# Two transformer layers with attention, gated mixing and SiLU feed-forward blocks

A Trainium2 kernel in raw Bass, and a series of changes to it. Each change is traced through the code, then its result is given.

The kernel runs eight matmul phases listed in `PHASES`, four for each of two layers, over 256 tokens of width 2048. The sync engine streams weight tiles into the four-slot `raw` ring; the scalar engine copies each half into `w_hi`, the vector engine writes the remainder into `w_lo`, and the tensor engine accumulates three products per tile in the PSUM tensor `acc`. The vector and scalar engines do the work between matmuls (norms, attention, gating, residual sums), delayed by two halves through `tails`, and transposes go through the shared PSUM tensor `turn`. The residual stream lives in `x_sb`; in phases 1, 3 and 5 a new sum is first put into `fresh(ph)` and then copied back. Counting semaphores such as `products_done`, `x_added`, `squared`, `kept`, `turned`, `act_took` and `dve_took` order the engines against each other and, in many places, one engine's accesses to its own earlier output.

## The inputs

The reference program's inputs, by name, type and shape:

~~~text
x: float32 [1, 256, 2048]
mixer_norm_w: float32 [2, 2048]
ffn_norm_w: float32 [2, 2048]
w_ffn_gate: float32 [2, 2048, 5632]
w_ffn_up: float32 [2, 2048, 5632]
w_ffn_down: float32 [2, 5632, 2048]
hyb_w_in: float32 [1, 2048, 3584]
hyb_q_norm_w: float32 [1, 64]
hyb_k_norm_w: float32 [1, 64]
hyb_sinks: float32 [1, 16]
hyb_gate_norm_w: float32 [1, 8, 128]
hyb_w_spatial: float32 [1, 8, 128, 128]
hyb_b_spatial: float32 [1, 8, 128]
hyb_w_out: float32 [1, 2048, 2048]
sb_w_qkv: float32 [1, 2048, 6144]
sb_w_out: float32 [1, 2048, 2048]
~~~

## The kernel

This version passes the check below. Parts that the changes do not touch are left out, as marked.

~~~python
from contextlib import ExitStack
import numpy as np
import concourse.bass as bass
import concourse.mybir as mybir
from concourse.alu_op_type import AluOpType as ALU
F32 = mybir.dt.float32
F32R = mybir.dt.float32r
ACTF = mybir.ActivationFunctionType
AX = mybir.AxisListType
P = 128
SEQ = 256
D = 2048
TT = SEQ // P
KT = D // P
CH = 512
FFN = 5632
FK = FFN // P
EPS = 1e-6
A_DIM, A_HEADS, A_KV = 64, 16, 4
A_PER = A_HEADS // A_KV
A_W, A_KVW = A_HEADS * A_DIM, A_KV * A_DIM
CHUNK = 64
B_GROUPS, B_DIM = 8, 128
B_W = B_GROUPS * B_DIM
C_DIM, C_HEADS = 128, 16
GRP = CH // P
IN_W = A_W + 2 * A_KVW + 2 * B_W
FULL = [4] * (KT // 4)
DOWN = [4] * 10 + [2, 2]
PHASES = [
    ("in", 1, 7, FULL), ("out", 4, 1, FULL), ("up", FFN // CH, 2, FULL), ("down", D // CH, 1, DOWN),
    ("qkv", 4, 3, FULL), ("out", 4, 1, FULL), ("up", FFN // CH, 2, FULL), ("down", D // CH, 1, DOWN),
]
RING = 4
class Phase:
    def __init__(self, n, unit0, chunk0, turn0):
        self.name, self.count, self.chunks, self.unit_tiles = PHASES[n]
        self.layer = 0 if n < 4 else 1
        self.units = self.chunks * len(self.unit_tiles)
        self.slots = 2 * self.units
        self.per_chunk = 2 * len(self.unit_tiles)
        self.unit0, self.half0, self.chunk0, self.turn0 = unit0, 2 * unit0, chunk0, turn0
        self.turns = {"in": 23, "out": 1, "up": 1, "down": 1 if n < 7 else 0, "qkv": 4}[self.name]
    def half(self, i, s):
        return self.half0 + i * self.slots + s
    def chunk(self, i, c):
        return self.chunk0 + i * self.chunks + c
    def last_half(self, i, c):
        return self.half(i, (c + 1) * self.per_chunk - 1)
    def turn(self, i, k=0):
        return self.turn0 + i * self.turns + k
    def tiles(self, s):
        q = s % self.per_chunk
        n = self.unit_tiles[q // 2] // 2
        return sum(self.unit_tiles[: q // 2]) + (q % 2) * n, n
def make_phases():
    out, unit0, chunk0, turn0 = [], 0, 0, 0
    for n in range(len(PHASES)):
        ph = Phase(n, unit0, chunk0, turn0)
        out.append(ph)
        unit0 += ph.count * ph.units
        if ph.name not in ("out", "down"):
            chunk0 += ph.count * ph.chunks
        turn0 += ph.count * ph.turns
    return out
PH = make_phases()
BLOCKS = 2 * A_KV
BLOCK0 = 22
IN_END = PH[0].slots
def block_start(n):
    return BLOCK0 + 4 * n
IN_TURNS = sorted(
    [(12, "k"), (21, "q0"), (29, "q1"), (44, "gate0"), (48, "mix0"), (IN_END, "gate1"), (IN_END + 4, "mix1")]
    + [(block_start(n) + 4, f"p{n}") for n in range(BLOCKS)]
    + [(block_start(n) + 5, f"o{n}") for n in range(BLOCKS)]
)
IN_TURN = {name: k for k, (_, name) in enumerate(IN_TURNS)}
ROOT = {name: n for n, name in enumerate(["x", "k", "q0", "q1", "g0", "g1", "ffn0", "mix1", "ffn1"])}
SLOPES = [float(np.float32(2.0 ** (-8.0 * (h + 1) / A_HEADS))) for h in range(A_HEADS)]
def roots_per(name):
    return {"x": TT, "k": TT * A_KV, "q0": TT * 8, "q1": TT * 8, "g0": TT * GRP, "g1": TT * GRP}.get(name, TT)
def tails(n, i, first, s, ahead):
    ph, t = PH[n], s - ahead
    out = []
    if not first:
        out.append((ph, i - 1, t + ph.slots))
    elif n:
        out.append((PH[n - 1], PH[n - 1].count - 1, t + PH[n - 1].slots))
    if t >= 0:
        out.append((ph, i, t))
    return out
RESIDUAL = {1: (0, 1, "ffn0"), 3: (1, 2, "mix1"), 5: (2, 3, "ffn1"), 7: (3, None, None)}
def diagonal(ap):
    return ap.rearrange("p (b k) -> p b k", b=3)[:, 0:3:2, :]
def build(nc, x, xT, normw, w_gate, w_up, w_down, w_in, qkw, sinks, gnw, ws, bs, w_out0, w_qkv, w_out1,
          ident, dist, tri, strict, out):
    es = ExitStack()
    with es:
        def sem(name):
            return es.enter_context(nc.semaphore(name))
        def sb(name, shape, dt=F32, ctx=None):
            return (ctx or es).enter_context(nc.sbuf_tensor(name, shape, dt))
        x_sb = sb("x_sb", [P, TT, D])
        xT_hi = sb("xT_hi", [P, KT, SEQ], F32R)
        xT_lo = sb("xT_lo", [P, KT, SEQ], F32R)
        raw = sb("raw", [P, RING, 4, CH])
        w_hi = sb("w_hi", [P, RING, 2, CH], F32R)
        w_lo = sb("w_lo", [P, RING, 2, CH], F32R)
        ident_sb = sb("ident_sb", [P, P])
        tri_sb = sb("tri_sb", [P, P])
# ... lines 111 to 160 left out
        acc = es.enter_context(nc.psum_tensor("acc", [P, 2, TT, CH], F32))
        turn = es.enter_context(nc.psum_tensor("turn", [P, 2 * CH], F32))
        zb = es.enter_context(nc.psum_tensor("zb", [P, 2 * CH], F32))
# ... lines 164 to 195 left out
        SMALL = [(ident_sb[:], ident), (tri_sb[:], tri), (strict_sb[:], strict), (dist_sb[:], dist),
                 (sinks_sb[:], sinks), (bs_sb[:], bs), (qkw_sb[:, 0:2], qkw), (gnw_sb[:], gnw),
                 (wsT[0:CHUNK], ws[0:CHUNK]), (wsT[CHUNK:P, :, CHUNK:P], ws[CHUNK:P, :, CHUNK:P])]
        def f32(ap):
            return ap.bitcast(F32)
        def lhs(ph):
            if ph.name == "out":
                return (m0_hi, m0_lo) if ph.layer == 0 else (m1_hi, m1_lo)
            return (hT_hi, hT_lo) if ph.name == "down" else (xT_hi, xT_lo)
        def fresh(ph):
            return hid if ph.name == "down" else (kv, qk1)[ph.layer]
        u_col, g_col = A_W + 2 * A_KVW, A_W + 2 * A_KVW + B_W
        IN_COLS = [A_W, 0, CH, g_col, u_col, g_col + CH, u_col + CH]
        def weights(ph, i, c):
            if ph.name == "in":
                return w_in, IN_COLS[c]
            if ph.name == "out":
                return (w_out0, w_out1)[ph.layer], i * CH
            if ph.name == "up":
                return (w_gate, w_up)[c][ph.layer], i * CH
            if ph.name == "down":
                return w_down[ph.layer], i * CH
            return w_qkv, i * CH + c * C_HEADS * C_DIM
        def acc_pair(ph, c):
            return c % 2
        block = es.enter_context(nc.Block())
        @block.sync
        def _(sp):
            for n, ph in enumerate(PH):
                def unit(i, u):
                    c, k = u // len(ph.unit_tiles), u % len(ph.unit_tiles)
                    nk, k0 = ph.unit_tiles[k], sum(ph.unit_tiles[:k])
                    w, col = weights(ph, i, c)
                    src = w.rearrange("(k p) n -> p k n", p=P)[:, k0:k0 + nk, bass.ds(col, CH)]
                    if n or u >= RING:
                        sp.wait_ge(lo_ready, 2 * (ph.unit0 + i * ph.units + u - RING) + 2)
                    sp.dma_start(raw[:, u % RING, 0:nk, :], src).then_inc(raw_landed[u % RING], 16)
                for u in range(ph.units):
                    if n == 0 and u < 4:
                        sp.dma_start(xT_raw[:, 4 * u:4 * u + 4, :], xT[:, 4 * u:4 * u + 4, :]).then_inc(xt_landed[u], 16)
                    unit(0, u)
                if ph.count > 1:
                    with sp.Fori(1, ph.count) as i:
                        for u in range(ph.units):
                            unit(i, u)
        @block.gpsimd
        def _(pool):
            nc.gpsimd.memset(wsT[CHUNK:P, :, 0:CHUNK], 0.0).then_inc(cleared, 1)
            pool.wait_ge(cleared, 1)
            nc.gpsimd.memset(ones_sb[:], 1.0).then_inc(cleared, 1)
            for dst, src in SMALL:
                pool.dma_start(dst, src).then_inc(small_landed, 16)
            last = PH[-1]
            base = 2 * D // CH * 3
            def store(i):
                pool.wait_ge(x_added, base + 2 * i + 2)
                pool.dma_start(out.rearrange("(t p) d -> p t d", p=P)[:, :, bass.ds(i * CH, CH)],
                               x_sb[:, :, bass.ds(i * CH, CH)]).then_inc(stored, 16)
            for i in range(last.count):
                store(i)
            pool.wait_ge(stored, 16 * last.count)
        @block.scalar
        def _(act):
            act.dma_start(normw_sb[:], normw).then_inc(nw_landed, 16)
            act.dma_start(x_sb[:], x.rearrange("(t p) d -> p t d", p=P)).then_inc(x_landed, 16)
            def half(ph, i, s):
                if ph is PH[0] and s < 8 and s % 2 == 0:
                    q = s // 2
                    act.wait_ge(xt_landed[q], 16)
                    if q == 0:
                        act.wait_ge(nw_landed, 16)
                    for k in range(4 * q, 4 * q + 4):
                        ins = nc.scalar.activation(xT_hi[:, k, :], xT_raw[:, k, :], ACTF.Copy, scale=normw_sb[:, 0, k:k + 1])
                    ins.then_inc(xt_hi, 1)
                u = s // 2
                _, nk = ph.tiles(s)
                if s % 2 == 0:
                    act.wait_ge(raw_landed[u % RING], 16 * (ph.unit0 // RING + i * (ph.units // RING) + u // RING + 1))
                if ph is not PH[0] or s >= RING:
                    act.wait_ge(products_done, 2 * (ph.half(i, s) - RING) + 2)
                k = (s % 2) * nk
                nc.scalar.activation(w_hi[:, s % RING, 0:nk, :], raw[:, u % RING, k:k + nk, :], ACTF.Copy).then_inc(hi_ready, 1)
            def take_hi(K, dst, src, scale=None):
                act.wait_ge(turned, K + 1)
                for n, (d, s) in enumerate(zip(dst, src)):
                    if scale is None:
                        ins = nc.scalar.activation(d, s, ACTF.Copy)
                    else:
                        ins = nc.scalar.activation(d, s, ACTF.Copy, scale=scale[n])
                ins.then_inc(act_took, 1)
            def take_root(name):
                r, n = ROOT[name], roots_per(name)
                act.wait_ge(root_var, r + 1)
                nc.scalar.activation(log[:, 0:n], var[:, 0:n], ACTF.Ln).then_inc(root_log, 1)
                act.wait_ge(root_log, r + 1)
                nc.scalar.activation(root[:, 0:n], log[:, 0:n], ACTF.Exp, scale=-0.5).then_inc(root_y, 1)
            def residual(ph, i, t):
                before, row, name = RESIDUAL[PH.index(ph)]
                if row is None:
                    return
                if t == ph.slots:
                    for tt in range(TT):
                        act.wait_ge(x_added, 2 * (before * (D // CH) + i) + tt + 1)
                        nc.scalar.activation(zb[:, tt * CH:(tt + 1) * CH], fresh(ph)[:, tt, :], ACTF.Square,
                                             accum_out=squares[:, tt, bass.ds(i, 1)]).then_inc(squared, 1)
                if t == ph.slots + 1:
                    take_hi(ph.turn(i), [xT_hi[:, bass.ds(i * 4 + k, 1), :] for k in range(4)],
                            [turn[:, k * SEQ:(k + 1) * SEQ] for k in range(4)],
                            [normw_sb[:, row, bass.ds(i * 4 + k, 1)] for k in range(4)])
                if t == ph.slots + 2:
                    nc.scalar.activation(x_sb[:, :, bass.ds(i * CH, CH)], fresh(ph)[:, :, :], ACTF.Copy).then_inc(kept, 1)
                    if isinstance(i, int) and i == ph.count - 1:
                        take_root(name)
            def in_work(t):
                ph = PH[0]
                if t in (2, 3):
                    if t == 2:
                        act.wait_ge(x_landed, 16)
                    else:
                        act.wait_ge(squared, 1)
                    nc.scalar.activation(qT[:, :, :].rearrange("p h t -> p (h t)"), x_sb[:, t - 2, :], ACTF.Square,
                                         accum_out=squares[:, t - 2, 0:1]).then_inc(squared, 1)
                if t == 4:
                    take_root("x")
                if t == 9:
                    act.wait_ge(acc_read, 2)
                    nc.scalar.activation(sq[:, :, 0:A_KVW], kv[:, :, 0:A_KVW], ACTF.Square).then_inc(a_squared, 1)
                    take_root("k")
                if t == 10:
                    for tt in range(TT):
                        src = kv[:, tt, A_KVW:].rearrange("p (h o d) -> p h o d", h=A_KV, o=1)
                        for o in range(2):
                            ins = nc.scalar.activation(v2[:, tt, :, o, :], src[:, :, 0, :], ACTF.Copy)
                    ins.then_inc(v_ready, 1)
                if t == 12:
                    take_hi(ph.turn(0, IN_TURN["k"]), [kT[:, 0:2, :].rearrange("p h t -> p (h t)")], [turn[:, 0:CH]], [qkw_sb[:, 1:2]])
                for b in range(2):
                    if t == 17 + 8 * b:
                        act.wait_ge(acc_read, 2 * (b + 1) + 2)
                        nc.scalar.activation(sq[:, :, :], qs[:, :, :], ACTF.Square).then_inc(a_squared, 1)
                    if t == 18 + 8 * b:
                        take_root(f"q{b}")
                    if t == 21 + 8 * b:
                        act.wait_ge(scale_ready, 1)
                        take_hi(ph.turn(0, IN_TURN[f"q{b}"]), [qT[:, 4 * b:4 * b + 2, :].rearrange("p h t -> p (h t)")],
                                [turn[:, 0:CH]], [qkw_sb[:, 2:3]])
                for b in range(2):
                    o = 16 * b
                    if t == 33 + o:
                        act.wait_ge(acc_read, 2 * (3 + 2 * b) + 2)
                        nc.scalar.activation(gs[:, :, :], gs[:, :, :], ACTF.Gelu_apprx_tanh).then_inc(g_gelu, 1)
                    if t == 34 + o:
                        act.wait_ge(g_gelu, b + 1)
                        nc.scalar.activation(sq[:, :, :], gs[:, :, :], ACTF.Square).then_inc(a_squared, 1)
                    if t == 35 + o:
                        take_root(f"g{b}")
                    if t == 41 + o:
                        act.wait_ge(acc_read, 2 * (4 + 2 * b) + 2)
                        nc.scalar.activation(us[:, :, :], us[:, :, :], ACTF.Gelu_apprx_tanh).then_inc(u_gelu, 1)
                    if t == (44, 58)[b]:
                        K = ph.turn(0, IN_TURN[f"gate{b}"])
                        act.wait_ge(turned, K + 1)
                        for g in range(GRP):
                            ins = nc.scalar.activation(sq[:, 1, g * P:(g + 1) * P], turn[:, CH + g * P:CH + (g + 1) * P],
# ... lines 360 to 364 left out
                for n in range(BLOCKS):
                    s, g, T = block_start(n), n // 2, n % 2
                    W = P * (T + 1)
                    if t == s + 2:
                        act.wait_ge(top_ready, n + 1)
                        for j in range(A_PER):
                            a = att[:, n % 2, j * W:(j + 1) * W]
                            nc.scalar.activation(a, a, ACTF.Exp, bias=neg_top[:, j:j + 1], accum_out=sums[:, j:j + 1])
                        nc.scalar.activation(sink_e[:, :], sink_e[:, :], ACTF.Exp).then_inc(exp_done, 1)
                    if t == s + 4:
                        w = CH if T else CH // 2
# ... lines 376 to 381 left out
            def up_work(ph, i, t):
                if t == 9:
                    act.wait_ge(acc_read, 2 * ph.chunk(i, 0) + 2)
                    nc.scalar.activation(hid[:, :, :], hid[:, :, :], ACTF.Silu).then_inc(silu_done, 1)
                if t == ph.slots + 1:
                    take_hi(ph.turn(i), [hT_hi[:, bass.ds(4 * i, 4), :]], [turn[:, :].rearrange("p (k t) -> p k t", k=4)])
            def qkv_work(ph, g, t):
# ... lines 389 to 393 left out
                for p in range(2):
                    n = 2 * g + p
                    if t == 18 + p:
                        act.wait_ge(z_done, n + 1)
                        nc.scalar.activation(zs[:, p], zv, ACTF.Copy).then_inc(z_copied, 1)
                    if t == 19 + 2 * p:
                        act.wait_ge(z_copied, n + 1)
                        nc.scalar.activation(work[:, p], zs[:, p], ACTF.Abs).then_inc(z_abs, 1)
                    if t == 20 + p:
                        act.wait_ge(z_abs, n + 1)
                        nc.scalar.activation(work[:, p], work[:, p], ACTF.Exp, scale=-1.0).then_inc(z_exp, 1)
                    if t == 20 + 2 * p:
                        act.wait_ge(z_exp, n + 1)
                        nc.scalar.activation(work[:, p], work[:, p], ACTF.Ln, bias=1.0).then_inc(z_log, 1)
                    if t == 23 + 2 * p:
                        act.wait_ge(diff_ready, n + 1)
                        nc.scalar.activation(work[:, p], work[:, p], ACTF.Exp).then_inc(w_exp, 1)
                    if t == 25 + 2 * p:
                        take_hi(ph.turn(g, 2 + p), [m1_hi[:, bass.ds(4 * g + 2 * p, 2), :]],
                                [turn[:, 0:CH].rearrange("p (h t) -> p h t", h=2)])
            def between(ph, i, t):
                if ph.name == "in":
                    in_work(t)
                elif ph.name == "up":
                    up_work(ph, i, t)
                elif ph.name == "qkv":
                    qkv_work(ph, i, t)
                else:
                    residual(ph, i, t)
            act.wait_ge(small_landed, 16 * len(SMALL))
            for n, ph in enumerate(PH):
                def iteration(i, first):
                    for s in range(ph.slots):
                        half(ph, i, s)
                        for work_of in tails(n, i, first, s, 2):
                            between(*work_of)
                iteration(0, True)
                if ph.count > 1:
                    with act.Fori(1, ph.count) as i:
                        iteration(i, False)
        @block.vector
        def _(dve):
            links = [0]
            def link(ins):
                links[0] += 1
                ins.then_inc(dve_chain, 1)
                dve.wait_ge(dve_chain, links[0])
            def half(ph, i, s):
                if ph is PH[0] and s < 8 and s % 2 == 0:
                    q = s // 2
                    dve.wait_ge(xt_hi, q + 1)
                    for k in range(4 * q, 4 * q + 4):
                        ins = nc.vector.scalar_tensor_tensor(out=xT_lo[:, k, :], in0=xT_raw[:, k, :], scalar=normw_sb[:, 0, k:k + 1],
                                                             in1=f32(xT_hi[:, k, :]), op0=ALU.mult, op1=ALU.subtract)
                    ins.then_inc(xt_lo, 1)
                _, nk = ph.tiles(s)
                k = (s % 2) * nk
                dve.wait_ge(hi_ready, ph.half(i, s) + 1)
                nc.vector.tensor_tensor(w_lo[:, s % RING, 0:nk, :], raw[:, (s // 2) % RING, k:k + nk, :],
                                        f32(w_hi[:, s % RING, 0:nk, :]), ALU.subtract).then_inc(lo_ready, 1)
            def evacuate(ph, i, c, dst, const=None):
                for tt in range(TT):
                    dve.wait_ge(products_done, 2 * ph.last_half(i, c) + tt + 1)
                    if const is None:
                        ins = nc.vector.tensor_scalar(dst[:, tt, :], acc[:, acc_pair(ph, c), tt, :], rstd[:, tt:tt + 1], None, ALU.mult)
                    else:
                        ins = nc.vector.tensor_scalar(dst[:, tt, :], acc[:, acc_pair(ph, c), tt, :], rstd[:, tt:tt + 1], const,
                                                      ALU.mult, ALU.mult)
                    ins.then_inc(acc_read, 1)
            def give_var(name, sums_in, width):
                n = roots_per(name)
                if sums_in is not None:
                    shape = sums_in.shape
                    dst = var[:, 0:n]
                    if len(shape) == 4:
                        dst = dst.rearrange("p (t h) -> p t h", t=shape[1])
                    link(nc.vector.tensor_reduce(dst, sums_in, AX.X, ALU.add))
                nc.vector.tensor_scalar(var[:, 0:n], var[:, 0:n], 1.0 / width, EPS, ALU.mult, ALU.add).then_inc(root_var, 1)
            def refine(name, dst=None):
                n = roots_per(name)
                y, v, w = root[:, 0:n], var[:, 0:n], step[:, 0:n]
                dve.wait_ge(root_y, ROOT[name] + 1)
                link(nc.vector.tensor_tensor(w, v, y, ALU.mult))
                link(nc.vector.tensor_tensor(w, w, y, ALU.mult))
                link(nc.vector.tensor_scalar(w, w, -0.5, 1.5, ALU.mult, ALU.add))
                link(nc.vector.tensor_tensor(y if dst is None else dst, y, w, ALU.mult))
            def take_lo(K, dst, src, hi, scale=None):
                dve.wait_ge(act_took, K + 1)
                for n, (d, s, h) in enumerate(zip(dst, src, hi)):
                    if scale is None:
                        ins = nc.vector.tensor_tensor(d, s, f32(h), ALU.subtract)
                    else:
                        ins = nc.vector.scalar_tensor_tensor(out=d, in0=s, scalar=scale[n], in1=f32(h), op0=ALU.mult, op1=ALU.subtract)
                ins.then_inc(dve_took, 1)
            def take(K, dst, src, scale=None):
                dve.wait_ge(turned, K + 1)
                if scale is None:
                    nc.vector.tensor_copy(dst, src).then_inc(dve_took, 1)
                else:
                    nc.vector.tensor_scalar(dst, src, scale, None, ALU.mult).then_inc(dve_took, 1)
            def residual(ph, i, t):
                before, row, name = RESIDUAL[PH.index(ph)]
                if t == ph.slots:
                    if before:
                        dve.wait_ge(kept, 4 * before + (i if row is not None else 0))
                    elif not (isinstance(i, int) and i == 0):
                        dve.wait_ge(kept, i)
                    for tt in range(TT):
                        dve.wait_ge(products_done, 2 * ph.last_half(i, 0) + tt + 1)
                        xs = x_sb[:, tt, bass.ds(i * CH, CH)]
                        dst = xs if row is None else fresh(ph)[:, tt, :]
                        nc.vector.tensor_tensor(dst, acc[:, 0, tt, :], xs, ALU.add).then_inc(x_added, 1)
                if row is None:
                    return
                if t == ph.slots + 1:
                    take_lo(ph.turn(i), [xT_lo[:, bass.ds(i * 4 + k, 1), :] for k in range(4)],
                            [turn[:, k * SEQ:(k + 1) * SEQ] for k in range(4)],
                            [xT_hi[:, bass.ds(i * 4 + k, 1), :] for k in range(4)],
                            [normw_sb[:, row, bass.ds(i * 4 + k, 1)] for k in range(4)])
                if isinstance(i, int) and i == ph.count - 1:
                    if t == ph.slots + 2:
                        dve.wait_ge(squared, TT + 2 * (before + 1) * (D // CH))
                        give_var(name, squares[:, :, :], D)
                    if t == ph.slots + 3:
                        refine(name, rstd[:, :])
            def in_work(t):
                ph = PH[0]
                if t == 4:
                    dve.wait_ge(squared, TT)
                    give_var("x", squares[:, :, 0:1], D)
                if t == 5:
                    refine("x", rstd[:, :])
                if t == 8:
                    evacuate(ph, 0, 0, kv)
                if t == 9:
                    dve.wait_ge(a_squared, 1)
                    give_var("k", sq[:, :, 0:A_KVW].rearrange("p t (h d) -> p t h d", h=A_KV), A_DIM)
                if t == 10:
                    refine("k")
                if t == 11:
                    for tt in range(TT):
                        for o in range(2):
                            ins = nc.vector.tensor_tensor(
                                k2[:, tt, :, o, :], kv[:, tt, 0:A_KVW].rearrange("p (h d) -> p h d", h=A_KV),
                                root[:, tt * A_KV:(tt + 1) * A_KV].unsqueeze(2).to_broadcast([P, A_KV, A_DIM]), ALU.mult)
                    ins.then_inc(k_ready, 1)
                if t == 12:
                    take(ph.turn(0, IN_TURN["k"]), kT[:, 2:4, :].rearrange("p h t -> p (h t)"), turn[:, CH:2 * CH], qkw_sb[:, 1:2])
                for b in range(2):
                    o = 8 * b
                    if t == 16 + o:
                        dve.wait_ge(v_ready, 1)
                        evacuate(ph, 0, 1 + b, qs)
                    if t == 18 + o:
# ... lines 548 to 551 left out
                    if t == 20 + o:
                        q = qs[:, :, :].rearrange("p t (h d) -> p (t h) d", d=A_DIM)
                        nc.vector.tensor_tensor(q, q, root[:, 0:16].unsqueeze(2).to_broadcast([P, 16, A_DIM]),
                                                ALU.mult).then_inc(q_ready, 1)
                    if t == 21 + o:
                        take(ph.turn(0, IN_TURN[f"q{b}"]), qT[:, 4 * b + 2:4 * b + 4, :].rearrange("p h t -> p (h t)"),
                             turn[:, CH:2 * CH], qkw_sb[:, 2:3])
                for b in range(2):
# ... lines 560 to 587 left out
                    if t == (45, 59)[b]:
                        dve.wait_ge(act_took, ph.turn(0, IN_TURN[f"gate{b}"]) + 1)
                        nc.vector.tensor_tensor(us[:, 1, :], us[:, 1, :], sq[:, 1, :], ALU.mult).then_inc(mix_ready, 1)
                    if t == (48, 60)[b]:
                        k = 8 + 4 * b
                        take_lo(ph.turn(0, IN_TURN[f"mix{b}"]), [m0_lo[:, k:k + 4, :].rearrange("p k t -> p (k t)")],
                                [turn[:, :]], [m0_hi[:, k:k + 4, :].rearrange("p k t -> p (k t)")])
                for n in range(BLOCKS):
                    s, g, T = block_start(n), n // 2, n % 2
                    W = P * (T + 1)
# ... lines 598 to 606 left out
                    if t == s + 1:
# ... lines 608 to 611 left out
                        nc.vector.tensor_tensor(sink_e[:, :], sk, top[:, :], ALU.subtract)
                        nc.vector.tensor_scalar(neg_top[:, :], top[:, :], -1.0, None, ALU.mult).then_inc(top_ready, 1)
                    if t == s + 3:
                        dve.wait_ge(exp_done, n + 1)
                        link(nc.vector.tensor_tensor(sums[:, :], sums[:, :], sink_e[:, :], ALU.add))
                        link(nc.vector.reciprocal(inv[:, :], sums[:, :]))
                        nc.vector.tensor_tensor(a, a, inv[:, :].unsqueeze(2).to_broadcast([P, A_PER, W]), ALU.mult).then_inc(p_ready, 1)
                    if t == s + 4:
                        if T:
# ... lines 621 to 628 left out
            def up_work(ph, i, t):
                if t == 8:
                    evacuate(ph, i, 0, hid)
                if t == 16:
                    dve.wait_ge(silu_done, ph.layer * ph.count + i + 1)
                    for tt in range(TT):
                        dve.wait_ge(products_done, 2 * ph.last_half(i, 1) + tt + 1)
                        nc.vector.scalar_tensor_tensor(out=hid[:, tt, :], in0=acc[:, 1, tt, :], scalar=rstd[:, tt:tt + 1],
                                                       in1=hid[:, tt, :], op0=ALU.mult, op1=ALU.mult).then_inc(acc_read, 1)
                if t == 17:
                    hv = hT_hi[:, bass.ds(4 * i, 4), :]
                    take_lo(ph.turn(i), [hT_lo[:, bass.ds(4 * i, 4), :]], [turn[:, :].rearrange("p (k t) -> p k t", k=4)], [hv])
            def qkv_work(ph, g, t):
# ... lines 642 to 652 left out
                for p in range(2):
                    n = 2 * g + p
                    if t == 21 + 2 * p:
                        dve.wait_ge(z_log, n + 1)
                        nc.vector.scalar_tensor_tensor(out=soft[:, p], in0=zs[:, p], scalar=0.0, in1=work[:, p],
                                                       op0=ALU.max, op1=ALU.add).then_inc(soft_made, 1)
                        dve.wait_ge(soft_made, n + 1)
                        for h in range(2):
# ... lines 661 to 677 left out
            def between(ph, i, t):
                if ph.name == "in":
                    in_work(t)
                elif ph.name == "up":
                    up_work(ph, i, t)
                elif ph.name == "qkv":
                    qkv_work(ph, i, t)
                else:
                    residual(ph, i, t)
            dve.wait_ge(small_landed, 16 * len(SMALL))
            nc.vector.tensor_scalar(qkw_sb[:, 2:3], qkw_sb[:, 0:1], A_DIM ** -0.5, None, ALU.mult).then_inc(scale_ready, 1)
            for n, ph in enumerate(PH):
                def iteration(i, first):
                    for s in range(ph.slots):
                        half(ph, i, s)
                        for work_of in tails(n, i, first, s, 2):
                            between(*work_of)
# ... lines 695 to 700 left out
        def _(pe):
            def stationary_ready(n, s):
# ... lines 703 to 708 left out
                if n == 1:
                    K = prev.turn(0, IN_TURN[f"o{2 * s + 1}" if s < 4 else f"mix{(s - 4) // 2}"])
                elif n == 5:
                    K = prev.turn(s // 2, 2 + s % 2)
                else:
                    K = prev.turn((k0 + nk - 1) // 4)
                pe.wait_ge(dve_took, K + 1)
            def accumulator_free(n, i, c, tt, first):
                ph = PH[n]
                if ph.name == "in":
                    if c >= 2:
                        pe.wait_ge(acc_read, 2 * ph.chunk(0, c - 2) + tt + 1)
                elif ph.name in ("out", "down"):
                    if first:
                        i0, c0 = {1: (0, 6), 3: (PH[2].count - 1, 0), 5: (PH[4].count - 1, 2), 7: (PH[6].count - 1, 0)}[n]
                        pe.wait_ge(acc_read, 2 * PH[n - 1].chunk(i0, c0) + tt + 1)
                    else:
                        pe.wait_ge(x_added, 2 * (RESIDUAL[n][0] * (D // CH) + i - 1) + tt + 1)
                elif first and c == 0:
                    pe.wait_ge(x_added, 2 * ((RESIDUAL[n - 1][0] + 1) * (D // CH) - 1) + tt + 1)
                elif c == 2:
                    pe.wait_ge(acc_read, 2 * ph.chunk(i, 0) + tt + 1)
                elif not first:
                    pe.wait_ge(acc_read, 2 * ph.chunk(i - 1, 2 if ph.chunks == 3 and c == 0 else c) + tt + 1)
            def half(n, i, s, first):
                ph = PH[n]
                c, q = s // ph.per_chunk, s % ph.per_chunk
                k0, nk = ph.tiles(s)
                hi, lo = lhs(ph)
                if first and c == 0:
                    stationary_ready(n, s)
                pe.wait_ge(lo_ready, ph.half(i, s) + 1)
                for tt in range(TT):
                    if q == 0:
                        accumulator_free(n, i, c, tt, first)
                    dst = acc[:, acc_pair(ph, c), tt, :]
                    for k in range(nk):
                        h, l = hi[:, k0 + k, tt * P:(tt + 1) * P], lo[:, k0 + k, tt * P:(tt + 1) * P]
                        wh, wl = w_hi[:, s % RING, k, :], w_lo[:, s % RING, k, :]
                        nc.tensor.matmul(dst, h, wh, start=q == 0 and k == 0, stop=False)
                        nc.tensor.matmul(dst, h, wl, start=False, stop=False)
                        ins = nc.tensor.matmul(dst, l, wh, start=False, stop=q == ph.per_chunk - 1 and k == nk - 1)
                    ins.then_inc(products_done, 1)
            def turn_free(K):
                if isinstance(K, int) and K == 0:
                    return
                pe.wait_ge(act_took, K)
                pe.wait_ge(dve_took, K)
            def turn_tiles(K, tiles):
                turn_free(K)
                for at, src in tiles:
                    ins = nc.tensor.transpose(turn[:, at:at + P], src, ident_sb[:, :])
                ins.then_inc(turned, 1)
            def turn_chunk(K, src):
                turn_tiles(K, [(k * SEQ + tt * P, src[:, tt, k * P:(k + 1) * P]) for k in range(4) for tt in range(TT)])
            def residual(ph, i, t):
                before, row, _ = RESIDUAL[PH.index(ph)]
                if row is not None and t == ph.slots + 1:
                    pe.wait_ge(x_added, 2 * (before * (D // CH) + i) + 2)
                    turn_chunk(ph.turn(i), fresh(ph))
            def in_work(t):
                ph = PH[0]
                if t == 12:
                    pe.wait_ge(small_landed, 16 * len(SMALL))
                    pe.wait_ge(cleared, 2)
                    pe.wait_ge(k_ready, 1)
                    turn_tiles(ph.turn(0, IN_TURN["k"]),
                               [(h * SEQ + tt * P, k2[:, tt, h].rearrange("p o d -> p (o d)")) for h in range(A_KV) for tt in range(TT)])
                for b in range(2):
                    if t == 21 + 8 * b:
                        pe.wait_ge(q_ready, b + 1)
                        turn_chunk(ph.turn(0, IN_TURN[f"q{b}"]), qs)
                    if t == (44, 56)[b]:
                        pe.wait_ge(g_ready, b + 1)
                        turn_free(ph.turn(0, IN_TURN[f"gate{b}"]))
                        for tt in range(TT):
                            for g in range(GRP):
                                ins = nc.tensor.matmul(turn[:, tt * CH + g * P:tt * CH + (g + 1) * P], wsT[:, GRP * b + g, :],
                                                       gs[:, tt, g * P:(g + 1) * P], start=True, stop=True)
                        ins.then_inc(turned, 1)
                    if t == (48, 60)[b]:
                        pe.wait_ge(mix_ready, b + 1)
                        turn_chunk(ph.turn(0, IN_TURN[f"mix{b}"]), us)
                for n in range(BLOCKS):
                    s, g, T = block_start(n), n // 2, n % 2
                    W = P * (T + 1)
                    if t == s:
                        K = ph.turn(0, IN_TURN["q0" if g < 2 else "q1"]) + 1
                        pe.wait_ge(act_took, K)
                        pe.wait_ge(dve_took, K)
                        if n:
                            pe.wait_ge(logits_read, n)
                        for j in range(A_PER):
                            o, at = 64 * (j % 2), (j % 2) * CH + (j // 2) * W
                            ins = nc.tensor.matmul(zb[:, at:at + W], qT[o:o + 64, 2 * g + j // 2, T * P:(T + 1) * P],
                                                   kT[o:o + 64, g, 0:W], start=True, stop=True)
                        ins.then_inc(logits_done, 1)
                    if t == s + 4:
                        pe.wait_ge(p_ready, n + 1)
                        a = att[:, n % 2, :]
                        if T:
                            tiles = [(k * CH + j * P, a[:, j * W + k * P:j * W + (k + 1) * P]) for k in range(2) for j in range(A_PER)]
                        else:
                            tiles = [((j // 2) * CH + (j % 2) * P, a[:, j * W:(j + 1) * W]) for j in range(A_PER)]
                        turn_tiles(ph.turn(0, IN_TURN[f"p{n}"]), tiles)
                    if t == s + 5:
                        pe.wait_ge(v_ready, 1)
                        turn_free(ph.turn(0, IN_TURN[f"o{n}"]))
                        for k in range(T + 1):
                            ins = nc.tensor.matmul(turn[:, 0:CH], v2[:, k, g].rearrange("p o d -> p (o d)"), pT[:, k, :],
                                                   start=k == 0, stop=k == T)
                        ins.then_inc(turned, 1)
            def up_work(ph, i, t):
                if t == ph.slots + 1:
                    pe.wait_ge(acc_read, 2 * ph.chunk(i, 1) + 2)
                    turn_chunk(ph.turn(i), hid)
# ... lines 825 to 864 left out
            def between(ph, i, t):
                if ph.name == "in":
                    in_work(t)
                elif ph.name == "up":
                    up_work(ph, i, t)
                elif ph.name == "qkv":
                    qkv_work(ph, i, t)
                else:
                    residual(ph, i, t)
            for n, ph in enumerate(PH):
                def iteration(i, first):
                    for s in range(ph.slots):
                        for work_of in tails(n, i, first, s, 0):
                            between(*work_of)
                        half(n, i, s, first)
# ... lines 880 to 897 left out
def kernel(x, mixer_norm_w, ffn_norm_w, w_ffn_gate, w_ffn_up, w_ffn_down, hyb_w_in, hyb_q_norm_w, hyb_k_norm_w,
# ... lines 899 to 901 left out
    def lay(a):
        return np.ascontiguousarray(np.asarray(a))
    def feature_major(w):
        return np.asarray(w).reshape(KT, P).T
# ... lines 906 to 922 left out
    aps = {n: nc.dram_tensor(f"in_{n}", a.shape, mybir.dt.from_np(a.dtype), kind="ExternalInput").ap() for n, a in arrays.items()}
    out = nc.dram_tensor("out_0", (SEQ, D), F32, kind="ExternalOutput").ap()
# ... lines 925 to 928 left out
~~~

## The check

Each version is built for the chip and then run in the instruction-level simulator with its race detector on. The run must end, and the outputs must be finite and agree with the reference within bounds. A version can fail by a data race (a PSUM bank conflict among them), a semaphore race, a deadlock, NaN or inf, wrong values, a read of memory that it has not written, or a refusal by the build. The simulator fills memory that was never written with NaN and refuses most reads of bytes that still belong to an earlier tile.

## Change 1, to the kernel above

~~~diff
--- before.py
+++ after.py
@@ -296,16 +296,14 @@
                 if t == ph.slots:
                     for tt in range(TT):
                         act.wait_ge(x_added, 2 * (before * (D // CH) + i) + tt + 1)
-                        nc.scalar.activation(zb[:, tt * CH:(tt + 1) * CH], fresh(ph)[:, tt, :], ACTF.Square,
+                        nc.scalar.activation(zb[:, 0:CH], x_sb[:, tt, bass.ds(i * CH, CH)], ACTF.Square,
                                              accum_out=squares[:, tt, bass.ds(i, 1)]).then_inc(squared, 1)
                 if t == ph.slots + 1:
                     take_hi(ph.turn(i), [xT_hi[:, bass.ds(i * 4 + k, 1), :] for k in range(4)],
                             [turn[:, k * SEQ:(k + 1) * SEQ] for k in range(4)],
                             [normw_sb[:, row, bass.ds(i * 4 + k, 1)] for k in range(4)])
-                if t == ph.slots + 2:
-                    nc.scalar.activation(x_sb[:, :, bass.ds(i * CH, CH)], fresh(ph)[:, :, :], ACTF.Copy).then_inc(kept, 1)
-                    if isinstance(i, int) and i == ph.count - 1:
-                        take_root(name)
+                if t == ph.slots + 2 and isinstance(i, int) and i == ph.count - 1:
+                    take_root(name)
             def in_work(t):
                 ph = PH[0]
                 if t in (2, 3):
~~~

The change makes the scalar engine's `residual` square the chunk from `x_sb` into `zb[:, 0:CH]` instead of from `fresh(ph)`, and removes its copy of `fresh(ph)` into `x_sb`. Two things are to be checked: whether `x_sb` holds the new sum when the Square reads it, and whether `kept` still reaches each value that the vector engine's `residual` waits for.

In phase 1 `RESIDUAL` gives `row` 1, so the vector engine's `dst = xs if row is None else fresh(ph)[:, tt, :]` picks `kv`, and `x_sb` is only an input. When `x_added` rises, `x_sb` still holds the old stream, and the Square sums the wrong data.

The removed Copy carried `.then_inc(kept, 1)`. The vector engine's `dve.wait_ge(kept, i)` asks for 0 at chunk 0 and for 1 at chunk 1, where `kept` is still 0, so it would stop there.

An earlier fault comes at chunk 0. Its two Squares, `tt` 0 and 1, both write `zb[:, 0:CH]`. Between them stands only the wait for `x_added` to go from 1 to 2, raised by vector additions that wait for neither of these Squares. `in_work` orders two Squares into the same `qT` bytes by `act.wait_ge(squared, 1)`; nothing like it stands here. The second write races with the first, before chunk 1 and before any output. The `zb` values are scratch, the sums going to separate `squares` columns, so this overlap alone breaks only the detector's rule.

Verdict: it fails with a data race.

Result: the version failed with a data race.

~~~text
RaceCondition: Single-core race (core 0)
WRITE(zb) without proper synchronization with prior op WRITE(zb) which is Activation instruction #190, but this WRITE is only synchronized with Activation instructions through #189.
Prior Instruction I-1403 : ACT Activation out=[dt.float32@zb_set:[[1024, 128], [1, 512]], dt.float32@squares_set:R[Activation_tmp_1401][[8, 128], [1, 1]]] in=[dt.float32@x_sb_set:R[Activation_tmp_1397][[4096, 128], [1, 512]], 0, 1, 0] func=ActivationFunctionType.Square  update:S[squared]++1
Current Instruction I-1419 : ACT Activation out=[dt.float32@zb_set:[[1024, 128], [1, 512]], dt.float32@squares_set:R[Activation_tmp_1417][[8, 128], [1, 1]]] in=[dt.float32@x_sb_set:R[Activation_tmp_1411][[4096, 128], [1, 512]], 0, 1, 0] func=ActivationFunctionType.Square  update:S[squared]++1
~~~

## Change 2, to the kernel above

~~~diff
--- before.py
+++ after.py
@@ -26,7 +26,7 @@
 GRP = CH // P
 IN_W = A_W + 2 * A_KVW + 2 * B_W
 FULL = [4] * (KT // 4)
-DOWN = [4] * 10 + [2, 2]
+DOWN = [4] * 5 + [2, 2] + [4] * 5
 PHASES = [
     ("in", 1, 7, FULL), ("out", 4, 1, FULL), ("up", FFN // CH, 2, FULL), ("down", D // CH, 1, DOWN),
     ("qkv", 4, 3, FULL), ("out", 4, 1, FULL), ("up", FFN // CH, 2, FULL), ("down", D // CH, 1, DOWN),
@@ -70,7 +70,7 @@
 def block_start(n):
     return BLOCK0 + 4 * n
 IN_TURNS = sorted(
-    [(12, "k"), (21, "q0"), (29, "q1"), (44, "gate0"), (48, "mix0"), (IN_END, "gate1"), (IN_END + 4, "mix1")]
+    [(13, "k"), (21, "q0"), (29, "q1"), (44, "gate0"), (48, "mix0"), (IN_END, "gate1"), (IN_END + 4, "mix1")]
     + [(block_start(n) + 4, f"p{n}") for n in range(BLOCKS)]
     + [(block_start(n) + 5, f"o{n}") for n in range(BLOCKS)]
 )
@@ -89,6 +89,7 @@
     if t >= 0:
         out.append((ph, i, t))
     return out
+LOG_EXP_SET = 6
 RESIDUAL = {1: (0, 1, "ffn0"), 3: (1, 2, "mix1"), 5: (2, 3, "ffn1"), 7: (3, None, None)}
 def diagonal(ap):
     return ap.rearrange("p (b k) -> p b k", b=3)[:, 0:3:2, :]
~~~

The change moves the two short units of `DOWN` to the middle, sets the sort key of `"k"` in `IN_TURNS` to 13, and adds a constant, `LOG_EXP_SET`. Two things are to be checked: whether `stationary_ready` still covers the `hT_hi` and `hT_lo` tiles that each half reads, and whether `IN_TURN["k"]` still matches the order in which the turns are issued.

`Phase.tiles` now walks five units of 4, two of 2 and five of 4: 44 = `FK` tiles in 12 units and 24 halves. Halves 0 to 9 read tiles 0 to 19 in pairs, halves 10 to 13 read tiles 20 to 23 singly, and halves 14 to 23 read tiles 24 to 43 in pairs. `up_work` fills `hT_hi` and `hT_lo` four tiles per turn, and `take_lo` raises `dve_took` after the scalar half. `stationary_ready` waits for `prev.turn((k0 + nk - 1) // 4)`: turn 5 for halves 10 to 13, turn 6 for half 14, turn 10 for half 23. That is the turn holding each half's last tile. Twelve units still divide by `RING`, so the `raw_landed` counts hold.

`IN_TURN` numbers the names by position in the sorted list, not by key. `"k"` moves from 12 to 13; the next keys are 21 for `"q0"` and 22 + 4 = 26 for `"p0"`. `"k"` keeps position 0 and all 23 entries keep theirs. `in_work` issues it at the literal `t == 12`, before `"q0"` at 21. `LOG_EXP_SET` only names a number.

Verdict: it passes the check.

Result: the version passed the check.

## Change 3, to the kernel above

~~~diff
--- before.py
+++ after.py
@@ -520,7 +520,7 @@
                 ph = PH[0]
                 if t == 4:
                     dve.wait_ge(squared, TT)
-                    give_var("x", squares[:, :, 0:1], D)
+                    give_var("x", squares[:, :, :], D)
                 if t == 5:
                     refine("x", rstd[:, :])
                 if t == 8:
~~~

The change makes the vector engine's `give_var("x", ...)` reduce over all columns of `squares` instead of column 0 alone. Two things are to be checked: whether the reduced shape matches the `var` columns that `roots_per("x")` gives, and whether every column of `squares` that is read has been written, with its share of the squares of `x_sb`, once `squared` reaches `TT`.

`roots_per("x")` is `TT` = 2, so `give_var` takes `var[:, 0:2]`. `squares[:, :, :]` has three dimensions, so the four-dimension branch is not used, and the reduction along `AX.X` leaves one value per partition and token tile. Source and destination agree: 128 by 2.

What raises `squared` to 2 is the pair of Squares at `t` 2 and 3. Each reads the whole row `x_sb[:, t - 2, :]`, 2048 elements, and puts its single sum into `accum_out=squares[:, t - 2, 0:1]`. So `dve.wait_ge(squared, TT)` stands for column 0 of both tiles and nothing more.

The other columns belong to the scalar engine's `residual`, which writes `squares[:, tt, bass.ds(i, 1)]` for `i` up to 3. That runs in the phase after this one, while `give_var("x", ...)` runs at `t == 4` of the first phase's 56 halves. The reduction therefore reads columns 1, 2 and 3 before their writers have run. Column 0 already holds the full sum, so those columns have no share to add; they are memory never written, which the simulator fills with NaN and the check refuses.

Verdict: it reads memory that it has not written, or goes out of bounds.

Result: the version read memory that it had not written, or went out of bounds.

~~~text
RuntimeError: Attempt to read data for sbuf tensor squares (id: 20) accessed memory that's partially uninitialized
~~~
